# A change to a kernel

A Trainium2 kernel in raw Bass. Each change is traced through the code before it is run; then its result is given, and at the end why.

## The inputs

From the reference program:

~~~python
D_MODEL = 1024
BATCH = 1
SEQ = 512
DEPTH = 2
GRID_W = 64
CTX_LEN = 256
HEAD_DIM = 128
N_HEADS = D_MODEL // HEAD_DIM
N_KV_HEADS = N_HEADS // 4
Q_GROUP = N_HEADS // N_KV_HEADS
Q_BLOCK = 128
ATTN_SCALE = HEAD_DIM ** -0.5
ROPE_THETA = 10000.0
ROPE_PAIRS = HEAD_DIM // 4
CONV_WIDTH = 31
CONV_CH = D_MODEL
POOL_WINDOWS = (2, 4, 8, 16)
POOL_GROUPS = len(POOL_WINDOWS)
POOL_CH = D_MODEL
POOL_GROUP_CH = POOL_CH // POOL_GROUPS
N_BRANCH = 3
D_FF = 2816
FFN_CONV_WIDTH = 3
N_MOD = 6
ATTN_W = N_HEADS * HEAD_DIM
KV_W = N_KV_HEADS * HEAD_DIM
Q_END = ATTN_W
K_END = Q_END + KV_W
V_END = K_END + KV_W
CONV_END = V_END + 2 * CONV_CH
POOL_END = CONV_END + POOL_CH
D_IN = POOL_END + N_BRANCH * D_MODEL
DEEPNORM_ALPHA = (2 * DEPTH) ** 0.25
DEEPNORM_BETA = (8 * DEPTH) ** -0.25
LN_EPS = 1e-5
RMS_EPS = 1e-6
PLE_DIM = 256
EPS = 1e-6
MLA_HEADS = 4
MLA_Q_RANK = 384
MLA_KV_RANK = 256
MLA_NOPE = 128
MLA_ROPE = 64
MLA_V = 128
MLA_WIDTH = MLA_HEADS * MLA_V
GLA_HEADS = 4
def setup_inputs(seed=0):
    out = dict(first_inputs(seed))
    for name, value in second_inputs(seed + 1).items():
        if name != "x":
            out[name + "_2"] = value
    return out
def setup_inputs(seed=0):
    import zlib
    import numpy as np
    out = dict(_drawn_inputs(seed))
    spreads = {}
    factors = {'ctx': 8.0,
     'c_ctx': 5.424,
     'b_ada': 4.355,
     'b_in': 8.0,
     'q_gain': 8.0,
     'k_gain': 8.0,
     'conv_dw_b': 8.0,
     'conv_ln_g': 8.0,
     'conv_ln_b': 8.0,
     'conv_pw_b': 8.0,
     'pool_scale': 6.181,
     'b_out': 7.228,
     'ffn_dw_b': 8.0,
     'ln_mix_2': 2.744,
     'mla_q_norm_2': 8.0,
     'mla_kv_norm_2': 8.0,
     'gla_b_gate_fwd_2': 3.775,
     'gla_b_gate_bwd_2': 3.639,
     'gla_out_norm_2': 5.497,
     'ple_norm_2': 200.0,
     'final_norm_2': 21.588}
    for name, (base, spread) in spreads.items():
        noise = np.random.default_rng([zlib.crc32(name.encode()), seed]).standard_normal(out[name].shape)
        drawn = base * np.exp(spread * noise) if base else spread * noise
        out[name] = jnp.asarray(drawn.astype(out[name].dtype))
    for name, factor in factors.items():
        out[name] = (out[name] * factor).astype(out[name].dtype)
    return out
~~~

## The kernel

This version passes the check below. Parts that the changes do not touch are left out, as marked.

~~~python
import concourse.bass as bass
from concourse import mybir
from contextlib import ExitStack, contextmanager
P = 128
D = 1024
CH = D // P
SEQ, CTX = 512, 256
TOK = SEQ + CTX
LAYERS = 2
HEADS, KV_HEADS, GROUP = 8, 2, 4
TAPS = 31
PAD = TAPS // 2
POOL_WINDOWS = (2, 4, 8, 16)
POOL_PAD = 8
DFF = 2816
FF_CH = DFF // P
FF_PARTS = (8, 8, 6)
N_MOD = 6
ALPHA = (2 * LAYERS) ** 0.25
ATTN_SCALE = float(P) ** -0.5
LN_EPS, RMS_EPS = 1e-5, 1e-6
UNIT = 8 * P
SLOTS = 4
MLA_HEADS, MLA_ROPE = 4, 64
MLA_SCALE = float(128 + MLA_ROPE) ** -0.5
Q_CH, KV_CH = 3, 2
GLA_HEADS, GLA_PAIRS, GLA_C = 4, 2, 64
GLA_CHUNKS = SEQ // GLA_C
GLA_TAU = 16.0
IN2_UNITS = 19
UQ_ENDS = (1, 3, 5, 9, 13)
U_CQ, U_CKV, U_KR, U_LR, U_GQ, U_GK, U_GA, U_GG = 0, 3, 5, 6, 7, 9, 11, 15
def columns(*names_and_counts):
    start, out = 0, {}
    for name, n in names_and_counts:
        out[name] = start
        start += n
    return out, start
# ... lines 39 to 44 left out
B_Q, B_K, B_V, B_CONV, B_GATE_IN, B_POOL, B_MERGE = 0, 8, 10, 12, 20, 28, 36
STAGES = []
# ... lines 47 to 69 left out
ADA_FIRST, ADA_SLOTS = 2 * CH, 4
ADA_LATER = (("conv", 4, (1, 1, 1)), ("gate0", 2, (1, 1, 2)))
RING, USE = {}, {}
# ... lines 73 to 77 left out
ROUNDS = _r
@contextmanager
def loop(eng, n):
    if n == 1:
        yield 0
    else:
        with eng.Fori(0, n) as i:
            yield i
def at(buf, start, n):
    return buf[:, start:start + n] if isinstance(start, int) else buf[:, bass.ds(start, n)]
def two_blocks(nc, weights, ada_w, pool_w, vec1_d, vec2_d, gla_w_d, x_d, cond_d, ple_d, pos_d, consts_d, rope_d,
               masks_d, x_mid, out):
    f32, f32r, i32 = mybir.dt.float32, mybir.dt.float32r, mybir.dt.int32
    ALU, ACT, AX = mybir.AluOpType, mybir.ActivationFunctionType, mybir.AxisListType
    ctx = ExitStack()
    with ctx:
        def sb(name, n, dt=f32):
            return ctx.enter_context(nc.sbuf_tensor(name, [P, n], dt))
        def sem(name):
            return ctx.enter_context(nc.semaphore(name))
        X = sb("x", CH * TOK)
        XH = sb("act_hi", CH * TOK, f32r)
        XL = sb("act_lo", CH * TOK, f32r)
        RAW = sb("w_raw", 2 * UNIT)
        WH = sb("w_hi", SLOTS * UNIT, f32r)
        WL = sb("w_lo", SLOTS * UNIT, f32r)
        TW, SUMS = 814, 792
        TMP = sb("tmp", 2 * TOK)
        VEC1T = sb("vec1", LAYERS * N_VEC1)
        VEC2T = sb("vec2", LAYERS * N_VEC2 + CH)
        GLA_W = sb("gla_w", LAYERS * 256)
        COND = sb("cond", CH * 2)
        MOD = sb("mod", LAYERS * N_MOD * CH * 2)
        GB = sb("gate_bias", LAYERS * CH * 2)
        BG = sb("qk_bias", HEADS + KV_HEADS)
        LNG, LNB = sb("ln_mod_gain", CH * 2), sb("ln_mod_bias", CH * 2)
        IDENT, PERM, ONES = sb("ident", P), sb("perm", P), sb("ones", P)
        RC = sb("inv_counts", 4 * 16)
        INVF = sb("inv_freq", 1)
        SMALL = sb("small", 40)
        CST = sb("cst", 3)
        EPS = (CST[:, 0:1], CST[:, 1:2])
        MASK = sb("gla_masks", 2 * P, i32)
        ARENA_N = 20318
        with nc.sbuf_tensor("arena", [P, ARENA_N], f32) as AR:
            pass
        with nc.sbuf_tensor("ffn_hi", [P, CH * TOK], f32r) as GH, nc.sbuf_tensor("ffn_lo", [P, CH * TOK], f32r) as GL:
            pass
        with nc.sbuf_tensor("arena_first", [P, ARENA_N - 2 * TOK - P], f32):
            with nc.sbuf_tensor("probs_hi", [P, TOK], f32r) as PH, nc.sbuf_tensor("probs_lo", [P, TOK], f32r) as PL, \
                    nc.sbuf_tensor("ident_r", [P, P], f32r) as IDR:
                pass
        PS = ctx.enter_context(nc.psum_tensor("ps", [P, SLOTS * 1024], f32))
        ADA_PS = 3 * 1024 + 512
        def ps(s, a=0, b=None):
            return PS[:, s * 1024 + a:s * 1024 + b]
        Q0, B0, K0, V0, SCR = 0, CH * TOK, 2 * CH * TOK, 2 * CH * TOK + 2 * TOK, 2 * CH * TOK + 2 * TOK + 1536
        def ada_slot(s, k=0, n=UNIT):
            a = s * UNIT + k
            return AR[:, K0 + a:K0 + a + n] if s < 3 else TMP[:, k:k + n]
        LN_R = SCR
        T1, T2, RIN = SCR, SCR + 1024, SCR + TW + 2 * SUMS
        COS, SIN = RIN + 2 * TOK, RIN + 2 * TOK + SEQ
        PADB, ACC0, ACC1 = SCR, SCR + TW, SCR + TW + SUMS
        POOLW = SCR + TW + 2 * SUMS
        PT = SCR
        SG, PWT = SCR, SCR
        APAD, CV, GT, FT = 2 * CH * TOK, 2 * CH * TOK + 1544, 2 * CH * TOK + 3088, 2 * CH * TOK + 4624
        SUM = CV
        U, COS2, SIN2, M0 = 0, IN2_UNITS * SEQ, IN2_UNITS * SEQ + SEQ, IN2_UNITS * SEQ + 2 * SEQ
        QN, KN, VV, PT2, R1, R2 = M0, M0 + 2048, M0 + 4096, M0 + 6144, M0 + 8448, M0 + 8960
        MLA_OUT = [U + c * SEQ for c in (2, 3, 0, 1)]
        RIN2 = KN
        GF, GQI, GKI, GQX, GKS, GKT, GST, GAM = (M0, M0 + 1024, M0 + 2048, M0 + 3072, M0 + 4096, M0 + 5120,
# ... lines 152 to 159 left out
        tile_free = [sem(f"tile_free{s}") for s in range(SLOTS)]
# ... lines 161 to 179 left out
        def on(l, name):
            if (l // LAYERS, name) not in named:
                named[l // LAYERS, name] = sem(f"block{l // LAYERS}_{name}")
            return named[l // LAYERS, name]
        def at_least(l, name, n):
            return on(l, name), n + per_layer[name] if l % LAYERS else n
        def v1(l, name, i=0, n=1):
            return at(VEC1T, l * N_VEC1 + VEC1[name] + i, n)
        def v2(l, name, i=0, n=1):
            return at(VEC2T, l * N_VEC2 + VEC2[name] + i, n)
        def spans(l):
            return ((0, SEQ), (SEQ, TOK)) if l == 0 else ((0, SEQ),)
        BOTH = ((0, SEQ), (SEQ, TOK))
        def width(l):
            return TOK if l == 0 else SEQ
        def unit_done(l, st, i, s):
            return (i + RING[l, st]) * SLOTS + s + 1
        def taken(l, st, t, k):
            return k + USE[l, st][t] + 1
        def emptied(l, st, t, k):
            return k + USE[l, st][t] + 2
        def use(i, s):
            return i * 2 + s // 2
        def turned(st, m, nk):
            if st != "mla":
                return [(PT + (m % 2) * nk * 2 * P, range(nk))]
            if m % 2 == 0:
                return [(PT2, range(nk))]
            return [(PT2 + nk * 2 * P, range(nk // 2)), (U + 4 * SEQ, range(nk // 2, nk))]
        def mod(l, m, c, j):
            return c * 2 + ((l * N_MOD + m) * CH * 2 + j)
# ... lines 211 to 214 left out
            def ada_load(n, slot):
                sp.dma_start(ada_slot(slot), ada_w[bass.ds(n, 1)].rearrange("o p n -> p (o n)"))\
                  .then_inc(ada_landed[slot], 16)
            def unit_load(r, s):
                sp.wait_ge(units_split, r * SLOTS + s - 1)
                sp.dma_start(RAW[:, (s % 2) * UNIT:(s % 2 + 1) * UNIT],
                             weights[bass.ds(r * SLOTS + s, 1)].rearrange("o p n -> p (o n)")).then_inc(raw_landed[s % 2], 16)
            def unit_loads(r0, r1):
                with sp.Fori(r0, r1) as r:
                    for s in range(SLOTS):
                        unit_load(r, s)
# ... lines 226 to 264 left out
            def split_unit(r, s):
                raw, w = RAW[:, (s % 2) * UNIT:(s % 2 + 1) * UNIT], slice(s * UNIT, (s + 1) * UNIT)
                pool.wait_ge(raw_landed[s % 2], r * 32 + (16 * (s // 2) + 16))
                pool.sem_inc(paced[1], 1)
                nc.gpsimd.tensor_tensor(WH[:, w], raw, ones, ALU.mult).then_inc(hi_done, 1)
                pool.wait_ge(hi_done, r * SLOTS + s + 1)
                nc.gpsimd.tensor_tensor(WL[:, w], raw, WH[:, w].bitcast(f32), ALU.subtract).then_inc(units_split, 1)
# ... lines 272 to 278 left out
        def _(pe):
            def linear(l, st, rounds, sp_, kt=CH, hi=XH, lo=XL, ready=None, between=None):
                with loop(pe, rounds) as i:
                    for s in range(SLOTS):
                        pe.wait_ge(units_split, unit_done(l, st, i, s))
                        pe.wait_ge(tile_free[s % 2], taken(l, st, s % 2, use(i, s)))
                        unit(s, s % 2, sp_, kt, hi, lo, l, ready if s == 0 else None,
                             between and (lambda n, k: between(i, s, n, k))).then_inc(units_used, 1)
            def unit(s, t, sp_, kt, hi, lo, l=0, ready=None, between=None):
                for n, (w, act) in enumerate(((WH, hi), (WL, hi), (WH, lo))):
                    for k in range(kt):
                        if ready and n != 1:
                            pe.wait_ge(*at_least(l, ready[n // 2][0], ready[n // 2][1] + k + 1))
                        if between:
                            between(n, k)
                        for a, b in sp_:
                            last = nc.tensor.matmul(ps(t, a, b), w[:, s * UNIT + k * P:s * UNIT + (k + 1) * P],
                                                    act[:, k * TOK + a:k * TOK + b],
                                                    start=(n == 0 and k == 0), stop=(n == 2 and k == kt - 1))
                return last
            def channel_sum(s, src, sp_, start, stop):
                for a, b in sp_:
                    last = nc.tensor.matmul(ps(s, a, b), ONES[:, :], src[:, a:b], start=start, stop=stop)
                return last
            def layer_norm_sums(l, nm, sp_):
                pe.wait_ge(tile_free[2], taken(l, nm, 2, 0))
                if nm == "cln":
                    for c in range(CH):
                        pe.wait_ge(*at_least(l, "conv_out", c + 1))
                        last = channel_sum(2, X[:, c * TOK:(c + 1) * TOK], sp_, c == 0, c == CH - 1)
                else:
                    pe.wait_ge(*at_least(l, nm + "_summed", 1))
                    last = channel_sum(2, AR[:, SUM:SUM + TOK], sp_, True, True)
                last.then_inc(on(l, nm + "_mean"), 1)
                square_sums(l, nm, sp_, 3)
            def square_sums(l, nm, sp_, slot, n=CH):
                pe.sem_inc(on(l, nm + "_sq_used"), 2)
                pe.wait_ge(tile_free[slot], taken(l, nm, slot, 0))
                for c in range(n):
                    pe.wait_ge(*at_least(l, nm + "_sq", c + 1))
                    channel_sum(slot, TMP[:, (c % 2) * TOK:(c % 2 + 1) * TOK], sp_, c == 0, c == n - 1)\
                        .then_inc(on(l, nm + "_sq_used"), 1)
            def attention(l, st, n, nk, scores, values):
                def s_tile(it):
                    pe.wait_ge(tile_free[it % 2], taken(l, st, it % 2, it // 2))
                    scores(it).then_inc(on(l, st + "_s"), 1)
                def t_tile(it):
                    pe.wait_ge(*at_least(l, st + "_lo", it + 1))
                    pe.wait_ge(tile_free[2], taken(l, st, 2, it))
                    for k in range(nk):
                        for part in (PH, PL):
                            last = nc.tensor.matmul(ps(2, k * P, (k + 1) * P), part[:, k * P:(k + 1) * P], IDR[:, :],
                                                    start=(part is PH), stop=(part is PL))
                    last.then_inc(on(l, st + "_t"), 1)
                def pair(m, half):
                    if half == 0:
                        pe.wait_ge(tile_free[2], emptied(l, st, 2, 2 * m + 1))
                        pe.wait_ge(tile_free[3], taken(l, st, 3, max(m - 1, 0)))
                    for start, keys in turned(st, m, nk):
                        for k in keys:
                            if k // (nk // 2) == half:
                                a = start + (k - keys[0]) * 2 * P
                                last = nc.tensor.matmul(ps(3, (m % 2) * 512, (m % 2) * 512 + 2 * P), values(m, k), AR[:, a:a + 2 * P],
                                                        start=(k == 0), stop=(k == nk - 1))
                    if half == 1:
                        last.then_inc(on(l, st + "_o"), 1)
                s_tile(0)
                s_tile(1)
                for it in range(n):
                    t_tile(it)
                    if it + 2 < n:
                        s_tile(it + 2)
                    if it >= 2:
                        pair(it // 2 - 1, it % 2)
                for half in range(2):
                    pair(n // 2 - 1, half)
            def ada_unit(col, slot):
                for k in range(CH):
                    ada_chunk(col, slot, k)
            def ada_chunk(col, slot, k):
                last = nc.tensor.matmul(at(PS, col + ADA_PS, 2), ada_slot(slot, k * P, P), COND[:, 2 * k:2 * k + 2],
                                        start=(k == 0), stop=(k == CH - 1))
                if k == CH - 1:
                    last.then_inc(on(0, "ada_used"), 1)
            def ada_units(first, each):
                per_round = SLOTS * sum(each)
                def between(i, s, n, k):
                    a0 = first + s * sum(each) + sum(each[:n])
                    step = CH // 2
                    for m in range(k * each[n], (k + step) * each[n]) if k % step == 0 else ():
                        a, chunk = a0 + m // CH, m % CH
                        if chunk == 0:
                            pe.wait_ge(ada_landed[a % ADA_SLOTS], i * (per_round // ADA_SLOTS * 16) + (a // ADA_SLOTS + 1) * 16)
                        ada_chunk(i * (2 * per_round) + 2 * a, a % ADA_SLOTS, chunk)
                return between
            def head_norm(l, st, c, s, k_use, sp2):
                k = c if st == "q" else c - HEADS
                src = at(AR, Q0 + c * TOK, SEQ) if st == "q" else AR[:, K0 + s * TOK:K0 + s * TOK + SEQ]
                pe.wait_ge(*at_least(l, "norm_sq", c + 1))
                pe.wait_ge(tile_free[2], taken(l, st, 2, k))
                channel_sum(2, TMP[:, (s % 2) * TOK:(s % 2 + 1) * TOK], sp2, True, True).then_inc(on(l, "norm_ms"), 1)
                pe.wait_ge(tile_free[s % 2], emptied(l, st, s % 2, k_use))
                pe.wait_ge(tile_free[3], taken(l, st, 3, k))
                nc.tensor.matmul(ps(3, 0, SEQ), PERM[:, :], src, start=True, stop=True).then_inc(on(l, "swapped"), 1)
            def block1(l):
# ... lines 384 to 417 left out
                for t in range(TOK // P):
                    if t % 4 == 0:
                        pe.wait_ge(tile_free[t // 4], taken(l, "kv", t // 4, 1))
                    for n, (w, act) in enumerate(((WH, XH), (WH, XL), (WL, XH))):
                        for k in range(CH):
                            slot = 2 + k // 4
                            last = nc.tensor.matmul(PS[:, t * 256:(t + 1) * 256],
                                                    act[:, k * TOK + t * P:k * TOK + (t + 1) * P],
                                                    w[:, slot * UNIT + (k % 4) * 256:slot * UNIT + (k % 4 + 1) * 256],
                                                    start=(n == 0 and k == 0), stop=(n == 2 and k == CH - 1))
                    if t == 3:
                        last.then_inc(on(l, "v_mm"), 1)
                        head_norm(l, "kv", HEADS + 1, 1, 0, BOTH)
                last.then_inc(units_used, 2)
                def heads(st, q0, nq, keys):
                    nk, k0 = len(keys), keys[0] * P
                    def scores(it):
                        hh, j = it // nq, it % nq
                        q, k = Q0 + hh * TOK + q0 + j * P, K0 + hh // GROUP * TOK + k0
                        for a in range(0, nk * P, 512):
                            b = min(a + 512, nk * P)
                            last = nc.tensor.matmul(ps(it % 2, a, b), AR[:, q:q + P], AR[:, k + a:k + b], start=True, stop=True)
                        return last
                    def values(m, k):
                        v = V0 + keys[k] * 256 + 2 * m // nq // GROUP * P
                        return AR[:, v:v + P]
                    attention(l, st, HEADS * nq, nk, scores, values)
                pe.wait_ge(*at_least(l, "norm_done", HEADS + KV_HEADS + 2))
                heads("attn", 0, 4, range(6))
                if l == 0:
                    heads("attn_ctx", SEQ, 2, range(4, 6))
                layer_norm_sums(l, "cln", sp_)
                linear(l, "u", 2, sp_)
# ... lines 451 to 473 left out
            def block2(l):
# ... lines 475 to 500 left out
                for j in range(14):
# ... lines 502 to 505 left out
                    pe.wait_ge(tile_free[s], taken(l, "uq", s, j // 2))
                    pe.wait_ge(*at_least(l, "c_lo", k0 + nk))
                    for n, (w, act) in enumerate(((WH, XH), (WH, XL), (WL, XH))):
                        for k in range(nk):
# ... lines 510 to 531 left out
                def scores(it):
                    h, j, r = it // 4, it % 4, 64 * (it // 4 % 2)
                    nc.tensor.matmul(ps(it % 2, 0, SEQ), AR[:, QN + h * SEQ + j * P:QN + h * SEQ + (j + 1) * P],
                                     AR[:, KN + h * SEQ:KN + (h + 1) * SEQ], start=True, stop=False)
                    q0 = U + (h // 2) * SEQ + j * P
                    return nc.tensor.matmul(ps(it % 2, 0, SEQ), AR[r:r + 64, q0:q0 + P],
                                            AR[r:r + 64, U + U_KR * SEQ:U + (U_KR + 1) * SEQ], start=False, stop=True)
                def values(m, k):
                    v = VV + k * SEQ + m // 2 * P
                    return AR[:, v:v + P]
                attention(l, "mla", 4 * MLA_HEADS, 4, scores, values)
                def gv(rows, t, h):
                    c = (2 * t + h // 2) * TOK + SEQ + (h % 2) * P
                    return X[rows, c:c + P]
                every = slice(0, P)
                for d in range(2):
# ... lines 548 to 576 left out
                    def a_tile(t):
                        s = t % 2
                        pe.wait_ge(tile_free[s], taken(l, f"gla_a{d}", s, t // 2))
                        for h in range(GLA_HEADS):
                            p, e = h // 2, h % 2
                            c0 = p * SEQ + t * P
                            last = nc.tensor.matmul(ps(s, e * 512 + p * P, e * 512 + (p + 1) * P),
                                                    AR[64 * e:64 * e + 64, GKI + c0:GKI + c0 + P],
                                                    AR[64 * e:64 * e + 64, GQI + c0:GQI + c0 + P], start=True, stop=True)
                        last.then_inc(on(l, f"a_mm{d}"), 1)
                    def o_tile(t):
# ... lines 588 to 590 left out
                        for h in range(GLA_HEADS):
# ... lines 592 to 597 left out
                            for n in todo:
                                q0 = GQX + p * SEQ + n * GLA_C
                                s0 = GST + (p * GLA_CHUNKS + n) * P
                                last = nc.tensor.matmul(PS[:, o0 + n * GLA_C:o0 + (n + 1) * GLA_C],
                                                        AR[64 * e:64 * e + 64, s0:s0 + P], AR[64 * e:64 * e + 64, q0:q0 + GLA_C],
                                                        start=False, stop=(d == 1 and t == 3 and n == todo[-1]),
                                                        skip_group_check=True)
                        last.then_inc(on(l, f"o_mm{d}"), 1)
# ... lines 606 to 620 left out
                for c in range(CH):
# ... lines 622 to 625 left out
                    for n, (w, act) in enumerate(((WH, XH), (WH, XL), (WL, XH))):
                        for k in range(2):
                            last = nc.tensor.matmul(
                                ps(t, 0, SEQ).rearrange("p (a b) -> p a b", a=2), w[:, u * UNIT + (s * 2 + k) * P:u * UNIT + (s * 2 + k + 1) * P],
                                act[:, :].rearrange("p (c t) -> p c t", c=CH)[:, 2 * k:2 * k + 2, SEQ:TOK],
                                start=(n == 0 and k == 0), stop=(n == 2 and k == 1))
                    if s == 3:
                        last.then_inc(units_used, 1 if u == 0 else 3)
# ... lines 634 to 641 left out
        def _(act):
            def tmp(u, n):
                return TMP[:, u * TOK:u * TOK + n]
            def rounded(l, nm, src, W, before=None):
                with act.Fori(0, CH // 2) as i:
                    for u in range(2):
                        if before:
                            before(i, u)
                        act.sem_inc(paced[0], 1)
                        nc.scalar.activation(at(XH, (i * 2 + u) * TOK, W), src(i, u), ACT.Copy).then_inc(on(l, nm + "_hi"), 1)
            def modulated_hi(l, nm, sp_):
                with act.Fori(0, CH // 2) as i:
                    for u in range(2):
                        act.wait_ge(*at_least(l, nm + "_t", i * 2 + u + 1))
                        act.sem_inc(paced[0], 1)
                        for j, (a, b) in enumerate(sp_):
                            last = nc.scalar.activation(at(XH, (i * 2 + u) * TOK + a, b - a), TMP[:, u * TOK + a:u * TOK + b],
                                                        ACT.Identity, bias=at(LNB, i * 4 + (2 * u + j), 1))
                        last.then_inc(on(l, nm + "_hi"), 1)
            def squares(l, nm, W, ready, slot, scale, eps, dst):
                with act.Fori(0, CH // SLOTS) as i:
                    for s in range(SLOTS):
                        ready(i, s)
                        act.wait_ge(*at_least(l, nm + "_sq_used", i * SLOTS + s + 1))
                        act.sem_inc(paced[0], 1)
                        nc.scalar.activation(tmp(s % 2, W), at(X, (i * SLOTS + s) * TOK, W), ACT.Square)\
                            .then_inc(on(l, nm + "_sq"), 1)
                act.wait_ge(*at_least(l, nm + "_sq_used", CH + 2))
                nc.scalar.activation(AR[:, dst:dst + W], ps(slot, 0, W), ACT.Sqrt, bias=eps, scale=scale).then_inc(tile_free[slot], 1)
            def layer_norm_squares(l, nm, W):
                squares(l, nm, W, lambda i, s: act.wait_ge(*at_least(l, nm + "_centered", i * SLOTS + s + 1)), 3, 1.0 / D, EPS[0], LN_R)
            def layer_norm_out(l, nm, bias, W):
                with act.Fori(0, CH) as c:
                    act.wait_ge(*at_least(l, nm + "_scaled", c + 1))
                    x = at(X, c * TOK, W)
                    act.sem_inc(paced[0], 1)
                    nc.scalar.activation(x, x, ACT.Identity, bias=v1(l, bias, c)).then_inc(on(l, nm + "_out"), 1)
            def evacuate(l, st, rounds, dst, func, bias, before=None):
                W = width(l)
                with act.Fori(0, rounds) as i:
                    for s in range(SLOTS):
                        act.wait_ge(units_used, unit_done(l, st, i, s))
                        if before:
                            before(i, s)
                        act.sem_inc(paced[0], 1)
                        nc.scalar.activation(dst(i, s, W), ps(s % 2, 0, W), func, bias=v1(l, "b_in", i * SLOTS + (bias + s)))\
                            .then_inc(tile_free[s % 2], 1)
            def scaled_residual(l, st, gate, bias, dst, done, first):
                with act.Fori(0, 2) as i:
                    for s in range(SLOTS):
                        act.wait_ge(units_used, unit_done(l, st, i, s))
                        act.wait_ge(*at_least(l, done, i * SLOTS + (first + s + 1)))
                        act.sem_inc(paced[0], 1)
                        for j, (a, b) in enumerate(spans(l)):
                            last = nc.scalar.activation(AR[:, dst + s * TOK + a:dst + s * TOK + b], ps(s % 2, a, b), ACT.Identity,
                                                        bias=at(GB, i * 8 + (l * CH * 2 + 2 * s + j), 1) if bias else 0.0,
                                                        scale=at(MOD, i * 8 + mod(l, gate, s, j), 1))
                        last.then_inc(tile_free[s % 2], 1)
            def attention(l, st, n, nk, scale, copy_out):
                def exponential(it):
                    act.wait_ge(*at_least(l, st + "_max", it + 1))
                    if it >= 2:
                        act.wait_ge(*at_least(l, st + "_lo", it - 1))
                    nc.scalar.activation(tmp(it % 2, nk * P), ps(it % 2, 0, nk * P), ACT.Exp, bias=SMALL[:, it % 2:it % 2 + 1],
                                         scale=scale, accum_out=SMALL[:, 2 + it % 2:3 + it % 2]).then_inc(tile_free[it % 2], 1)
                exponential(0)
                for it in range(n):
                    act.wait_ge(*at_least(l, st + "_inv", it + 1))
                    if it:
                        act.wait_ge(*at_least(l, st + "_t", it))
                    nc.scalar.activation(PH[:, 0:nk * P], tmp(it % 2, nk * P), ACT.Copy, scale=SMALL[:, 6 + it % 2:7 + it % 2])\
                        .then_inc(on(l, st + "_hi"), 1)
                    if it + 1 < n:
                        exponential(it + 1)
                    if it % 2 and it >= 3:
                        out_of(l, st, (it - 3) // 2, copy_out)
                out_of(l, st, n // 2 - 1, copy_out)
            def out_of(l, st, m, copy_out):
                act.wait_ge(*at_least(l, st + "_o", m + 1))
                copy_out(m, ps(3, (m % 2) * 512, (m % 2) * 512 + 2 * P)).then_inc(tile_free[3], 1)
            def block1(l):
                W = width(l)
                if l == 0:
                    act.wait_ge(on(0, "mod"), 1)
                    with act.Fori(0, CH // 2) as i:
                        for u in range(2):
                            for j, (a, b) in enumerate(BOTH):
                                last = nc.scalar.activation(at(XH, (i * 2 + u) * TOK + a, b - a), at(X, (i * 2 + u) * TOK + a, b - a),
                                                            ACT.Identity, bias=at(MOD, i * 4 + mod(0, 0, u, j), 1),
                                                            scale=at(MOD, i * 4 + mod(0, 1, u, j), 1))
                            last.then_inc(on(l, "h_hi"), 1)
                with act.Fori(0, 4) as i:
                    for u in range(2):
                        act.wait_ge(units_used, unit_done(l, "conv", i, 2 * u))
                        act.sem_inc(paced[0], 1)
                        nc.scalar.activation(at(AR, Q0 + (i * 2 + u) * TOK, W), ps(0, 0, W), ACT.Identity,
                                             bias=v1(l, "b_in", i * 2 + (B_CONV + u))).then_inc(tile_free[0], 1)
                        act.wait_ge(units_used, unit_done(l, "conv", i, 2 * u + 1))
# ... lines 740 to 745 left out
                def head(st, c, s, i, k, dst, gain, w):
                    t = s % 2
                    act.wait_ge(units_used, unit_done(l, st, i, s))
                    if st == "q":
                        act.wait_ge(*at_least(l, "glu", c + 1))
                    act.wait_ge(*at_least(l, "norm_ms", c + 1))
                    act.sem_inc(paced[0], 1)
                    nc.scalar.activation(tmp(t, w), ps(t, 0, w), ACT.Square, bias=v1(l, "b_in", c)).then_inc(on(l, "norm_sq"), 1)
                    nc.scalar.activation(dst, ps(t, 0, w), ACT.Identity, bias=at(BG, c, 1), scale=v1(l, gain)).then_inc(tile_free[t], 1)
                def head_root(st, c, s, w):
                    act.wait_ge(*at_least(l, "norm_ms", c + 3))
                    act.wait_ge(*at_least(l, "norm_done", c + 1))
                    nc.scalar.activation(AR[:, RIN + (s % 2) * TOK:RIN + (s % 2) * TOK + w], ps(2, 0, w), ACT.Sqrt, bias=EPS[1],
                                         scale=1.0 / P).then_inc(tile_free[2], 1)
# ... lines 760 to 767 left out
                for s, n in enumerate((1024, 512)):
# ... lines 769 to 771 left out
                    else:
                        act.wait_ge(units_used, unit_done(l, "kv", 0, 3))
                    nc.scalar.activation(AR[:, V0 + 1024 * s:V0 + 1024 * s + n], ps(s, 0, n), ACT.Copy).then_inc(tile_free[s], 1)
                def heads(st, q0, nq, nk):
                    def copy_out(m, o):
                        hh = 2 * m // nq
                        a = Q0 + hh * TOK + q0 + 2 * m % nq * P
                        return nc.scalar.activation(AR[:, a:a + 2 * P], o, ACT.Identity, bias=v1(l, "b_in", B_V + hh // GROUP))
                    attention(l, st, HEADS * nq, nk, ATTN_SCALE, copy_out)
                heads("attn", 0, 4, 6)
                if l == 0:
                    heads("attn_ctx", SEQ, 2, 2)
                layer_norm_squares(l, "cln", W)
                act.wait_ge(*at_least(l, "cln_scaled", CH))
# ... lines 786 to 788 left out
                for c in range(CH):
                    act.wait_ge(*at_least(l, "mixed", 2 * (c // 2) + 2))
                    nc.scalar.activation(AR[:, B0 + c * TOK:B0 + c * TOK + W], ps(c % 2, 0, W), ACT.Copy,
                                         scale=v1(l, "pool_scale", c)).then_inc(tile_free[c % 2], 1)
                evacuate(l, "gate2", 2, lambda i, s, w: AR[:, SG + s * TOK:SG + s * TOK + w], ACT.Sigmoid, B_MERGE + 2 * CH,
# ... lines 794 to 814 left out
                for p, n in enumerate(FF_PARTS):
                    first = sum(FF_PARTS[:p])
                    with act.Fori(0, n // 2) as i:
                        for u in range(2):
                            act.wait_ge(units_used, unit_done(l, f"up{p}", i, 2 * u))
                            for m, (a, b) in enumerate(spans(l)):
                                a0 = APAD + u * 772 + 1 + a + m
                                last = nc.scalar.activation(AR[:, a0:a0 + b - a], ps(0, a, b), ACT.Copy)
                            last.then_inc(tile_free[0], 1)
                            act.wait_ge(*at_least(l, "ff_conv", i * 2 + (first + u + 1)))
# ... lines 825 to 835 left out
            def rms_hi(l, nm):
                for c in range(CH):
                    act.wait_ge(*at_least(l, nm + "_t", c + 1))
                    nc.scalar.activation(XH[:, c * TOK:c * TOK + SEQ], AR[:, (R1, R2)[c % 2]:(R1, R2)[c % 2] + SEQ], ACT.Copy)\
                        .then_inc(on(l, nm + "_hi"), 1)
            def block2(l):
# ... lines 842 to 851 left out
                for n in range(IN2_UNITS):
# ... lines 853 to 857 left out
                    else:
                        i_ = nc.scalar.activation(dst, ps(s, 0, SEQ), ACT.Copy if n < U_GA else ACT.Silu)
                    i_.then_inc(tile_free[s], 1)
                act.wait_ge(tile_free[0], emptied(l, "in", 0, 2))
                act.wait_ge(tile_free[1], emptied(l, "in", 1, 1))
# ... lines 863 to 876 left out
                for t in range(4):
                    i_ = nc.scalar.activation(X[:, :].rearrange("p (c t) -> p c t", c=CH)[:, 2 * t:2 * t + 2, SEQ:TOK],
                                              PS[:, 2048 + t * SEQ:2048 + (t + 1) * SEQ].rearrange("p (a b) -> p a b", a=2), ACT.Copy)
                    if t % 2:
                        i_.then_inc(tile_free[2 + t // 2], 1)
                for j in range(14):
                    u = j // 2 if j < 6 else 3 if j < 10 else 4
# ... lines 884 to 887 left out
                    a = (QN + j * SEQ if j < 4 else U + (j - 4) * SEQ if j < 6 else KN + (j - 6) * SEQ if j < 10
                         else VV + (j - 10) * SEQ)
                    nc.scalar.activation(AR[:, a:a + SEQ], ps(j % 2, 0, SEQ), ACT.Copy).then_inc(tile_free[j % 2], 1)
                attention(l, "mla", 4 * MLA_HEADS, 4, MLA_SCALE,
                          lambda m, o: nc.scalar.activation(at(AR, MLA_OUT[m // 2] + m % 2 * 2 * P, 2 * P), o, ACT.Copy))
                for d in range(2):
                    bias = "b_gate_f" if d == 0 else "b_gate_b"
                    both = range(GLA_PAIRS)
                    def gate(g, p):
                        return AR[:, g + p * SEQ:g + (p + 1) * SEQ]
# ... lines 898 to 915 left out
                    for p in both:
                        act.wait_ge(*at_least(l, f"kt_mm{d}", p + 1))
                        nc.scalar.activation(gate(GKT, p), ps(p, 0, SEQ), ACT.Copy).then_inc(tile_free[p], 1)
                act.wait_ge(*at_least(l, "o_mm1", 4))
                for h in range(GLA_HEADS):
                    nc.scalar.activation(AR[:, GQI + h * SEQ:GQI + (h + 1) * SEQ], PS[:, 2048 + h * 512:2048 + (h + 1) * 512],
                                         ACT.Square).then_inc(on(l, "o_sq"), 1)
                for h in range(GLA_HEADS):
# ... lines 924 to 926 left out
                    if h % 2:
                        i_.then_inc(tile_free[h // 2], 1)
                for h in range(GLA_HEADS):
                    act.wait_ge(*at_least(l, "y_t", h + 1))
# ... lines 931 to 953 left out
        def _(dve):
            V = nc.vector
            def tmp(u, n):
                return TMP[:, u * TOK:u * TOK + n]
            def split(hi, lo, src):
                V.tensor_copy(hi, src)
                dve.drain()
                return V.tensor_tensor(lo, src, hi.bitcast(f32), ALU.subtract)
            def rest(l, nm, src, W):
                with dve.Fori(0, CH // 2) as i:
                    for u in range(2):
                        c0 = (i * 2 + u) * TOK
                        dve.wait_ge(*at_least(l, nm + "_hi", i * 2 + u + 1))
                        V.tensor_tensor(at(XL, c0, W), src(i, u), at(XH, c0, W).bitcast(f32), ALU.subtract).then_inc(on(l, nm + "_lo"), 1)
            def center(l, nm, W):
                dve.wait_ge(*at_least(l, nm + "_mean", 1))
                with dve.Fori(0, CH) as c:
                    x = at(X, c * TOK, W)
                    V.scalar_tensor_tensor(x, ps(2, 0, W), -1.0 / D, x, ALU.mult, ALU.add).then_inc(on(l, nm + "_centered"), 1)
                dve.drain().then_inc(tile_free[2], 1)
            def inverse_root(l, nm, W):
                dve.wait_ge(tile_free[3], emptied(l, nm, 3, 0))
                V.reciprocal(AR[:, LN_R:LN_R + W], AR[:, LN_R:LN_R + W])
                dve.drain()
            def scale(l, nm, gain, W):
                with dve.Fori(0, CH) as c:
                    x = at(X, c * TOK, W)
                    V.scalar_tensor_tensor(x, x, v1(l, gain, c), AR[:, LN_R:LN_R + W], ALU.mult, ALU.mult).then_inc(on(l, nm + "_scaled"), 1)
            def streams(a, start, n):
                return a[:, start:start + n].rearrange("p (c j) -> p c j", j=2)
            def fold(l, ln, lm, m):
                g = v1(l, ln + "_g", 0, CH).unsqueeze(2).to_broadcast([P, CH, 2])
                b = v1(l, ln + "_b", 0, CH).unsqueeze(2).to_broadcast([P, CH, 2])
                shift, sc = streams(MOD, mod(lm, m, 0, 0), 2 * CH), streams(MOD, mod(lm, m + 1, 0, 0), 2 * CH)
                V.tensor_tensor(streams(LNG, 0, 2 * CH), sc, g, ALU.mult)
                V.tensor_tensor(streams(LNB, 0, 2 * CH), sc, b, ALU.mult)
                dve.drain()
                V.tensor_tensor(streams(LNB, 0, 2 * CH), streams(LNB, 0, 2 * CH), shift, ALU.add)
                dve.drain()
            def modulated(l, nm, sp_):
                with dve.Fori(0, CH // 2) as i:
                    dve.drain()
                    for u in range(2):
                        for j, (a, b) in enumerate(sp_):
                            last = V.scalar_tensor_tensor(TMP[:, u * TOK + a:u * TOK + b], at(X, (i * 2 + u) * TOK + a, b - a),
                                                          at(LNG, i * 4 + (2 * u + j), 1), AR[:, LN_R + a:LN_R + b], ALU.mult, ALU.mult)
                        last.then_inc(on(l, nm + "_t"), 1)
                    for u in range(2):
                        dve.wait_ge(*at_least(l, nm + "_hi", i * 2 + u + 1))
# ... lines 1003 to 1024 left out
                a = mod(l, m0, 0, 0)
                V.tensor_tensor(streams(MOD, a, 2 * n), streams(PS, ADA_PS + a, 2 * n),
                                v1(l, "b_ada", m0 * CH, n).unsqueeze(2).to_broadcast([P, n, 2]), ALU.add)
                dve.drain()
                for m in (1, 4):
                    if m0 <= m < m1:
                        a = mod(l, m, 0, 0)
                        V.tensor_scalar(MOD[:, a:a + 2 * CH], MOD[:, a:a + 2 * CH], 1.0, None, ALU.add)
                if m0 <= 2 < m1:
                    V.tensor_tensor(streams(GB, l * 2 * CH, 2 * CH), streams(MOD, mod(l, 2, 0, 0), 2 * CH),
                                    v1(l, "b_out", 0, CH).unsqueeze(2).to_broadcast([P, CH, 2]), ALU.mult)
            def attention(l, st, n, nk, scale):
                def maximum(it):
                    dve.wait_ge(*at_least(l, st + "_s", it + 1))
                    V.tensor_reduce(SMALL[:, 4 + it % 2:5 + it % 2], ps(it % 2, 0, nk * P), AX.X, ALU.max)
                    dve.drain()
                    V.tensor_scalar(SMALL[:, it % 2:it % 2 + 1], SMALL[:, 4 + it % 2:5 + it % 2], -scale, None, ALU.mult)\
                        .then_inc(on(l, st + "_max"), 1)
                def inverse(it):
                    dve.wait_ge(tile_free[it % 2], emptied(l, st, it % 2, it // 2))
                    V.reciprocal(SMALL[:, 6 + it % 2:7 + it % 2], SMALL[:, 2 + it % 2:3 + it % 2]).then_inc(on(l, st + "_inv"), 1)
                def copy(it):
                    dve.wait_ge(*at_least(l, st + "_t", it + 1))
                    m = it // 2
                    if m >= 2:
                        dve.wait_ge(*at_least(l, st + "_o", m - 1))
                    for start, keys in turned(st, m, nk):
                        n_ = len(keys)
                        i_ = V.tensor_copy(AR[:, start:start + n_ * 2 * P].rearrange("p (k q) -> p k q", k=n_)[:, :, it % 2 * P:(it % 2 + 1) * P],
                                           ps(2, keys[0] * P, (keys[-1] + 1) * P).rearrange("p (k q) -> p k q", k=n_))
                    i_.then_inc(tile_free[2], 1)
                dve.drain()
                V.tensor_copy(IDR[:, :], IDENT[:, :])
                dve.drain()
                maximum(0)
                inverse(0)
                for it in range(n):
                    if it:
                        copy(it - 1)
                    dve.wait_ge(*at_least(l, st + "_hi", it + 1))
                    V.scalar_tensor_tensor(PL[:, 0:nk * P], tmp(it % 2, nk * P), SMALL[:, 6 + it % 2:7 + it % 2],
                                           PH[:, 0:nk * P].bitcast(f32), ALU.mult, ALU.subtract).then_inc(on(l, st + "_lo"), 1)
                    if it + 1 < n:
                        maximum(it + 1)
                        inverse(it + 1)
                copy(n - 1)
            def convolve(l, W):
                n = W + (PAD if l == 0 else 0)
                dve.drain()
                V.memset(AR[:, PADB:PADB + TW], 0.0)
                dve.drain()
                with dve.Fori(0, CH // 2) as i:
                    for u in range(2):
                        c = i * 2 + u
                        dve.wait_ge(tile_free[0], emptied(l, "conv", 0, c))
                        dve.wait_ge(tile_free[1], emptied(l, "conv", 1, c))
                        for m, (a, b) in enumerate(spans(l)):
                            p0 = PADB + PAD + a + m * PAD
                            last = V.tensor_tensor(AR[:, p0:p0 + b - a], at(AR, c * TOK + (Q0 + a), b - a), at(AR, c * TOK + (B0 + a), b - a), ALU.mult)
                        last.then_inc(on(l, "glu"), 1)
                        dve.wait_ge(*at_least(l, "glu", c + 1))
                        for j in range(TAPS):
                            w = v1(l, "dw_w", c * TAPS + j)
                            src = AR[:, PADB + j:PADB + j + n]
                            acc = (ACC0, ACC1)[j % 2]
                            acc = AR[:, acc:acc + n]
                            if j == 0:
                                t = V.tensor_scalar(acc, src, w, v1(l, "dw_b", c), ALU.mult, ALU.add)
                            elif j == 1:
                                t = V.tensor_scalar(acc, src, w, None, ALU.mult)
                            else:
                                dve.wait_ge(*at_least(l, "taps", c * TAPS + (j - 1)))
                                t = V.scalar_tensor_tensor(acc, src, w, acc, ALU.mult, ALU.add)
                            t.then_inc(on(l, "taps"), 1)
                        dve.wait_ge(*at_least(l, "taps", c * TAPS + TAPS))
                        for m, (a, b) in enumerate(spans(l)):
                            o = a + m * PAD
                            last = V.tensor_tensor(at(X, c * TOK + a, b - a), AR[:, ACC0 + o:ACC0 + o + b - a],
                                                   AR[:, ACC1 + o:ACC1 + o + b - a], ALU.add)
                        last.then_inc(on(l, "conv_out"), 1)
# ... lines 1105 to 1137 left out
            def block1(l):
                W = width(l)
# ... lines 1140 to 1198 left out
                center(l, "cln", W)
                dve.wait_ge(tile_free[3], emptied(l, "attn_ctx", 3, HEADS - 1) if l == 0 else emptied(l, "attn", 3, 2 * HEADS - 1))
                with dve.Fori(0, CH) as c:
                    q = at(AR, c * TOK + Q0, W)
# ... lines 1203 to 1298 left out
            def normed(l, nm, n, form):
                for c in range(0, n, 2):
                    pair = [(d, AR[:, r:r + SEQ]) for d, r in ((c, R1), (c + 1, R2)) if d < n]
                    dve.drain()
                    for d, t in pair:
                        form(d, t).then_inc(on(l, nm + "_t"), 1)
                    for d, t in pair:
                        dve.wait_ge(*at_least(l, nm + "_hi", d + 1))
                        V.tensor_tensor(XL[:, d * TOK:d * TOK + SEQ], t, XH[:, d * TOK:d * TOK + SEQ].bitcast(f32), ALU.subtract)\
                            .then_inc(on(l, nm + "_lo"), 1)
            def rms_split(l, st, nm, gain):
                r = AR[:, RIN2:RIN2 + SEQ]
                dve.wait_ge(tile_free[2], emptied(l, st, 2, 0))
                V.reciprocal(r, r)
                dve.drain()
                normed(l, nm, CH, lambda c, t: V.scalar_tensor_tensor(t, X[:, c * TOK:c * TOK + SEQ], v2(l - LAYERS, gain, c), r,
                                                                       ALU.mult, ALU.mult))
            def block2(l):
# ... lines 1317 to 1323 left out
                    def beside(buf):
                        return buf[:, :].rearrange("p (c t) -> p c t", c=CH)[:, 2 * k:2 * k + 2, SEQ:TOK]
# ... lines 1326 to 1332 left out
                def low_rank(n, t):
                    r, gain = (roots[0], v2(l - LAYERS, "q_norm", n)) if n < Q_CH else (roots[1], v2(l - LAYERS, "kv_norm", n - Q_CH))
                    return V.scalar_tensor_tensor(t, AR[:, U + n * SEQ:U + (n + 1) * SEQ], gain, AR[:, r:r + SEQ], ALU.mult, ALU.mult)
# ... lines 1336 to 1350 left out
                def gate(g, p):
                    return AR[:, g + p * SEQ:g + (p + 1) * SEQ]
                def u_(c):
                    return AR[:, U + c * SEQ:U + (c + 1) * SEQ]
                def chunks(a):
                    return a.rearrange("p (n c) -> p n c", c=GLA_C)
# ... lines 1357 to 1361 left out
                def mla_out(h):
                    q = at(AR, MLA_OUT[h], SEQ)
                    dve.wait_ge(tile_free[3], emptied(l, "mla", 3, 2 * h + 1))
                    V.tensor_tensor(q, q, u_(U_GA + h), ALU.mult)
                    dve.drain()
                    split(XH[:, h * TOK:h * TOK + SEQ], XL[:, h * TOK:h * TOK + SEQ], q).then_inc(on(l, "y_lo"), 1)
# ... lines 1368 to 1400 left out
                    def state(p, n):
                        return AR[:, GST + (p * GLA_CHUNKS + n) * P:GST + (p * GLA_CHUNKS + n + 1) * P]
# ... lines 1403 to 1428 left out
                for p in both:
# ... lines 1430 to 1434 left out
                    for h, t in pair:
                        i_ = V.scalar_tensor_tensor(t, PS[:, 2048 + h * 512:2048 + (h + 1) * 512], v2(l - LAYERS, "out_norm"),
                                                    AR[:, GQX + h * SEQ:GQX + (h + 1) * SEQ], ALU.mult, ALU.mult)
                    i_.then_inc(tile_free[2 + p], 1)
                    dve.drain()
                    for h, t in pair:
# ... lines 1441 to 1479 left out
def _blocks(np, w):
    k, n = w.shape
    return w.reshape(k // P, P, n // P, P).transpose(2, 1, 0, 3).reshape(n // P, P, k)
def _units(np, w):
    b = _blocks(np, w)
    return np.concatenate([b, np.zeros(b.shape[:2] + (UNIT - b.shape[2],), b.dtype)], axis=2)
def _packed(np, w):
    b = _blocks(np, w).transpose(1, 0, 2).reshape(P, -1)
    b = np.concatenate([b, np.zeros((P, -b.shape[1] % UNIT), b.dtype)], axis=1)
    return b.reshape(P, -1, UNIT).transpose(1, 0, 2)
def _rows(np, w):
    k, n = w.shape
    return w.reshape(k // P, P, n).transpose(1, 0, 2).reshape(P, -1, UNIT).transpose(1, 0, 2)
def _turns(np, units, n):
    return np.concatenate([units, np.zeros((n - len(units), P, UNIT), units.dtype)])
# ... lines 1495 to 1525 left out
def _per_channel(np, v):
    return v.reshape(-1, P).T if v.ndim == 1 else v.reshape(v.shape[0], -1, P).transpose(2, 1, 0).reshape(P, -1)
def _channel_major(np, t):
    return t.T.reshape(-1, P, t.shape[0]).transpose(1, 0, 2)
def kernel(**inputs):
# ... lines 1531 to 1560 left out
    misc[:, 64] = np.tile(inv, 4)
# ... lines 1562 to 1576 left out
    args = [nc.dram_tensor(n, v.shape, mybir.dt.from_np(v.dtype), kind="ExternalInput").ap() for n, v in arrays.items()]
    x_mid = nc.dram_tensor("x_mid", (P, CH * TOK), mybir.dt.float32, kind="Internal").ap()
    out = nc.dram_tensor("out", (P, CH, SEQ), mybir.dt.float32, kind="ExternalOutput").ap()
# ... lines 1580 to 1583 left out
~~~

## The check

Each version is built for the chip and then run in the instruction-level simulator with its race detector on. The run must end, and the outputs must be finite and agree with the reference within bounds. A version can fail by a data race, a semaphore race, a deadlock, NaN or inf, wrong values, a read of memory that it has not written, or a refusal by the build. The simulator fills memory that was never written with NaN and refuses most reads of bytes that still belong to an earlier tile.

## Change 1, to the kernel above

~~~diff
--- before.py
+++ after.py
@@ -345,9 +345,9 @@
                 s_tile(0)
                 s_tile(1)
                 for it in range(n):
-                    t_tile(it)
                     if it + 2 < n:
                         s_tile(it + 2)
+                    t_tile(it)
                     if it >= 2:
                         pair(it // 2 - 1, it % 2)
                 for half in range(2):
@@ -704,6 +704,17 @@
                         act.wait_ge(*at_least(l, st + "_lo", it - 1))
                     nc.scalar.activation(tmp(it % 2, nk * P), ps(it % 2, 0, nk * P), ACT.Exp, bias=SMALL[:, it % 2:it % 2 + 1],
                                          scale=scale, accum_out=SMALL[:, 2 + it % 2:3 + it % 2]).then_inc(tile_free[it % 2], 1)
+                def copy(it):
+                    act.wait_ge(*at_least(l, st + "_t", it + 1))
+                    m = it // 2
+                    if m >= 2:
+                        act.wait_ge(*at_least(l, st + "_o", m - 1))
+                    for start, keys in turned(st, m, nk):
+                        n_ = len(keys)
+                        i_ = nc.scalar.activation(
+                            AR[:, start:start + n_ * 2 * P].rearrange("p (k q) -> p k q", k=n_)[:, :, it % 2 * P:(it % 2 + 1) * P],
+                            ps(2, keys[0] * P, (keys[-1] + 1) * P).rearrange("p (k q) -> p k q", k=n_), ACT.Copy)
+                    i_.then_inc(tile_free[2], 1)
                 exponential(0)
                 for it in range(n):
                     act.wait_ge(*at_least(l, st + "_inv", it + 1))
@@ -711,11 +722,15 @@
                         act.wait_ge(*at_least(l, st + "_t", it))
                     nc.scalar.activation(PH[:, 0:nk * P], tmp(it % 2, nk * P), ACT.Copy, scale=SMALL[:, 6 + it % 2:7 + it % 2])\
                         .then_inc(on(l, st + "_hi"), 1)
+                    if it:
+                        copy(it - 1)
                     if it + 1 < n:
                         exponential(it + 1)
-                    if it % 2 and it >= 3:
-                        out_of(l, st, (it - 3) // 2, copy_out)
-                out_of(l, st, n // 2 - 1, copy_out)
+                    if it % 2 == 0 and it >= 4:
+                        out_of(l, st, (it - 4) // 2, copy_out)
+                copy(n - 1)
+                for m in (n // 2 - 2, n // 2 - 1):
+                    out_of(l, st, m, copy_out)
             def out_of(l, st, m, copy_out):
                 act.wait_ge(*at_least(l, st + "_o", m + 1))
                 copy_out(m, ps(3, (m % 2) * 512, (m % 2) * 512 + 2 * P)).then_inc(tile_free[3], 1)
@@ -1043,31 +1058,19 @@
                 def inverse(it):
                     dve.wait_ge(tile_free[it % 2], emptied(l, st, it % 2, it // 2))
                     V.reciprocal(SMALL[:, 6 + it % 2:7 + it % 2], SMALL[:, 2 + it % 2:3 + it % 2]).then_inc(on(l, st + "_inv"), 1)
-                def copy(it):
-                    dve.wait_ge(*at_least(l, st + "_t", it + 1))
-                    m = it // 2
-                    if m >= 2:
-                        dve.wait_ge(*at_least(l, st + "_o", m - 1))
-                    for start, keys in turned(st, m, nk):
-                        n_ = len(keys)
-                        i_ = V.tensor_copy(AR[:, start:start + n_ * 2 * P].rearrange("p (k q) -> p k q", k=n_)[:, :, it % 2 * P:(it % 2 + 1) * P],
-                                           ps(2, keys[0] * P, (keys[-1] + 1) * P).rearrange("p (k q) -> p k q", k=n_))
-                    i_.then_inc(tile_free[2], 1)
                 dve.drain()
                 V.tensor_copy(IDR[:, :], IDENT[:, :])
                 dve.drain()
                 maximum(0)
                 inverse(0)
                 for it in range(n):
-                    if it:
-                        copy(it - 1)
+                    if it + 1 < n:
+                        maximum(it + 1)
                     dve.wait_ge(*at_least(l, st + "_hi", it + 1))
                     V.scalar_tensor_tensor(PL[:, 0:nk * P], tmp(it % 2, nk * P), SMALL[:, 6 + it % 2:7 + it % 2],
                                            PH[:, 0:nk * P].bitcast(f32), ALU.mult, ALU.subtract).then_inc(on(l, st + "_lo"), 1)
                     if it + 1 < n:
-                        maximum(it + 1)
                         inverse(it + 1)
-                copy(n - 1)
             def convolve(l, W):
                 n = W + (PAD if l == 0 else 0)
                 dve.drain()
~~~

### Trace

1. Hunks in order.
 - PE `attention`: `s_tile(it + 2)` now precedes `t_tile(it)`. Touches score slots 0/1 and transpose slot 2.
 - ACT `attention`, first part: new `copy(it)` reads `ps(2, ...)`, writes the `turned` ranges of `AR`, waits `_t` and `_o`, increments `tile_free[2]`.
 - ACT, second part: `copy(it - 1)` goes after the `PH` write, `out_of` moves to even `it >= 4`, and the tail runs `copy(n - 1)` and two `out_of` calls.
 - DVE `attention`: `copy` is removed with its waits on `_t` and `_o`; `maximum(it + 1)` moves above the wait for `_hi`.

2. PE order: can `s_tile(it + 2)` block `t_tile(it)` for ever? At it=0, `s_tile(2)` waits `taken(..., 0, 1)`, which `exponential(0)` supplies. That needs `maximum(0)`, which needs `s_tile(0)`, already issued. Then `t_tile(0)` waits `_lo` 1, which needs `PH` tile 0, after `inverse(0)`. DVE at it=0 first runs `maximum(1)`, needing `_s` 2, also issued. At it=7, `s_tile(9)` needs `exponential(7)`, issued in ACT trip 6, which waits `_max` 8 from DVE trip 6, which waits `_s` 8 from PE trip 5. Each dependency reaches backward, so no cycle. At it=n-2 and n-1 there is no score tile to issue.

3. ACT schedule against `pair`. `pair(m, 0)` runs in PE trip 2m+2 and needs `emptied(l, st, 2, 2*m+1)`: `copy(2m+1)`, in ACT trip 2m+2. That copy waits `_t` 2m+2, from PE trip 2m+1. It also waits `_o` m-1, i.e. `pair(m-2)`, ended in PE trip 2m-1. `pair(m)` also needs `taken(..., 3, m-1)`, i.e. `out_of(m-2)`, now in ACT trip 2m, whose `_o` m-1 is likewise from PE trip 2m-1. No cycle.
 With n=32: trips 4,6,...,30 run `out_of(0)` to `out_of(13)`, the tail 14 and 15; all 16 once. The final `pair(15)` needs `out_of(13)` and `copy(31)`, both before the tail's blocking waits. With n=16: trips 4 to 14 give 0 to 5, the tail 6 and 7. The copies number n, so `tile_free[2]` still gets one increment per transpose tile.

4. The new ACT operands: a PSUM read with `ACT.Copy`, fp32 written to SBUF, with three-dimensional patterns whose dim 0 is the partition. The Trainium skill lists ScalarE as a reader of PSUM at any dtype. For "mla" with odd m there are two pieces, 2 keys each; the increment sits on the second. Does that cover the first? The skill describes ScalarE's queue as strict FIFO, and the single `i_.then_inc` follows both pieces on that queue. Legal.

5. Slot 2 banks: `t_tile(it)` waits for `copy(it - 1)`, and `copy` waits for `_t`, so PE and ACT are never in that slot together. Slot 3: `pair(m)` writes half `m % 2`, each 512 fp32, one bank; `out_of(m-1)` reads the other, and reuse waits for `out_of(m-2)`. No bank conflict.

6. DVE move of `maximum`. `maximum(it + 1)` rewrites `SMALL[:, (it+1)%2]`, last read by `exponential(it - 1)`. `inverse(it - 1)` earlier on DVE waited `emptied` for that exponential. The accumulator column written by `exponential(it + 1)` was last read by `inverse(it - 1)`, for which ACT waited `_inv` it. `PL` written in trip it was read by `t_tile(it - 1)`; does losing the direct DVE wait on `_t` expose it? DVE waits `_hi` it+1, and ACT issues that write only after `act.wait_ge(*at_least(l, st + "_t", it))`. Covered inside the loop.

7. `PT` is now written by ACT, and it equals `SCR`, which also holds `T1`, `T2` and `RIN` used before attention. Could `copy(0)` overtake DVE work there? `copy(0)` waits `_t` 1, `t_tile(0)` waits `_lo` 1, and that increment follows `dve.drain()` at the head of DVE `attention`. Ordered. Between the two block-1 attentions, ACT's tail waits on every `_o`, so old `PT` reads are finished before the first copy of "attn_ctx".

8. The removed waits at the end of DVE `attention`: the old `copy(n - 1)` waited `_t` n, so DVE left only after PE's last `t_tile` had finished. Now trip n-1 ends with the `PL` write incrementing `_lo`; with `it + 1 < n` false, nothing follows. What does DVE write next? For l == 0 both ACT and PE run "attn" and then "attn_ctx". The latter's `exponential` needs `attn_ctx_max`, which only DVE `attention` increments, so DVE enters that function again. Its first actions are:
 `dve.drain()`
 `V.tensor_copy(IDR[:, :], IDENT[:, :])`
 Neither waits for PE.

9. Who reads `IDR` at that time? `t_tile(31)` of "attn" waits `_lo` 32, the very increment DVE made last, then issues 12 matmuls (6 keys, `PH` and `PL`) with `IDR[:, :]` as an operand, and only then increments `attn_t` 32. DVE's last knowledge of PE is through `_hi` 32, which implies `attn_t` 31, hence only `t_tile(30)`. `dve.drain()` empties DVE alone. So the `IDR` write and the reads by `t_tile(31)` start from the same event with nothing between them.
 Would another wait order them? `maximum(0)` of "attn_ctx" waits `_s` 1, issued by PE after all "attn" work, but it stands after the `IDR` write. The DVE call site is left out (inside block1). An unseen wait there would have been redundant with the old `copy(n - 1)`, and the printed lines hold none.
 The bytes written equal those present, so values would survive, but the race detector sees an unordered write and read.

10. Remaining places. After the "mla" attention, with left-out lines between, comes `mla_out` on DVE, which waits `tile_free[3]` through `emptied`, so PE has finished the heads concerned. `center` waits `cln_mean`, which PE gives after attention. Neither adds a second fault.

11. Weighing: the schedule closes without a cycle, counts match, and banks and operands are legal. The lost wait on the last `_t` leaves the rewrite of `IDR` for layer 0's "attn_ctx" unordered with PE's last transpose of "attn"; it holds on every schedule, since no semaphore joins the two. A data race on SBUF is the forecast, short of an unseen wait between the two DVE calls.

Verdict before the run: it fails with a data race (chance of passing: 8 in 100).

### Result

The version failed with a data race.

~~~text
RaceCondition: Single-core race (core 0)
READ(ident_r) without proper synchronization with prior op WRITE(ident_r) which is DVE instruction #509, but this READ is only synchronized with DVE instructions through #508.
Prior Instruction I-17856 : DVE TensorCopy out=[dt.float32r@ident_r_set:[[128, 128], [1, 128]]] in=[dt.float32@ident_set:[[128, 128], [1, 128]]] 
Current Instruction I-2773 :  PE Matmult wait:S[tile_free2]>=42 out=[dt.float32@ps_set+2048:[[4096, 128], [1, 128]]] in=[dt.float32r@ident_r_set:[[128, 128], [1, 128]], dt.float32r@probs_hi_set:[[768, 128], [1, 128]]] start_tensor_calc=True stop_tensor_calc=False tile_size=(128, 128) tile_position=(0, 0) 
~~~

## Trying a fix

Step 9 found this fault. The reader is I-2773 on PE, `t_tile(31)` of "attn"; likely `tile_free2` 42 is 31 plus 10 head norms plus 1. The writer, I-17856, DVE #509, refills `IDR` for "attn_ctx". A wait for `_t` n on leaving DVE `attention` restores the join for every caller.

~~~diff
--- before.py
+++ after.py
@@ -1072,4 +1072,5 @@
                     if it + 1 < n:
                         inverse(it + 1)
+                dve.wait_ge(*at_least(l, st + "_t", n))
             def convolve(l, W):
                 n = W + (PAD if l == 0 else 0)
~~~

DVE leaves `attention` only after the last transpose has read `IDR`, `PH` and `PL`, so the next refill is ordered after it. No cycle arises: `t_tile(n - 1)` needs `_lo` n, already issued, and `copy(n - 2)`, which ACT runs in its trip n-1 without anything later from DVE. No count changes. The remaining risk is a left-out place that relied on DVE making the copies, such as the reuse of the `turned` ranges. Chance of passing: 85 in 100.

The patched version passed the check.

The run confirms the cure in the simulator; the patched version was not run on a chip. The added wait puts the last reads of `IDR` before the next refill. What it gives up is the early exit of the vector engine from `attention`, in all its calls; no run showed that "mla" or layer 1's "attn" needs it. The ten head norms rest on left-out `USE` lines. By the code, a wait for the last `_t` of "attn" before the refill of "attn_ctx" alone would give the same order; that was not run.

## Why change 1 failed

The rule, from the code and the message, is that a write must be ordered after another engine's earlier reads of the same bytes. Before the change `copy(n - 1)` supplied that order: its wait for `_t` n kept the vector engine inside `attention` until the last transpose had read `IDR`. Only the checker objects: by the code the refill writes the bytes already there. A chip was not run.

The trace in hindsight. The forecast was right. Steps 8 and 9 decided it, and both hold. Step 9 also guessed that a wait at the left-out call site "would have been redundant"; the message settles the doubt, since no wait ordered the pair. The pass of the patched version supports steps 2 to 7 in the simulator: the new order of the queues, the moved copies and the bank use stand there unchanged. It does not test step 10 alone, because the added wait also stands at the end of the "mla" attention and before `center`.

To carry over. When a copy with its waits moves to another engine, list what the old engine writes next, the setup of a second call to the same function included, and find a remaining wait that covers the other engines' last reads of it.
